# A change to a kernel

A Trainium2 kernel in Tile for eight cores. Each change is traced through the code before it is run; then its result is given, and at the end why.

## The inputs

From the reference program:

~~~python
D_MODEL = 2048
BATCH = 1
SEQ = 512
DEPTH = 2
CHUNK = 64
QBLOCK = 128
ATT_WIDTH = D_MODEL // 2
DIFF_HEAD_DIM = 64
DIFF_V_DIM = 2 * DIFF_HEAD_DIM
DIFF_HEADS = ATT_WIDTH // DIFF_V_DIM
SSM_WIDTH = D_MODEL // 2
SSM_HEAD_DIM = 64
SSM_HEADS = SSM_WIDTH // SSM_HEAD_DIM
SSM_GROUPS = 2
SSM_STATE = 128
CONV_WIDTH = 4
XBC_WIDTH = SSM_WIDTH + 2 * SSM_GROUPS * SSM_STATE
EVEN_IN = 4 * ATT_WIDTH + SSM_WIDTH + XBC_WIDTH + SSM_HEADS
POOL_WINDOWS = (2, 4, 8, 16)
POOL_WIDTH = D_MODEL
POOL_NGROUPS = len(POOL_WINDOWS)
POOL_GROUP = POOL_WIDTH // POOL_NGROUPS
N_EVEN = (DEPTH + 1) // 2
N_ODD = DEPTH // 2
DEEPNORM_ALPHA = (2.0 * DEPTH) ** 0.25
DEEPNORM_BETA = (8.0 * DEPTH) ** -0.25
LN_EPS = 1e-5
RMS_EPS = 1e-5
kernel_name = "hybrid_diffattn_ssd_pool_deepnorm"
F32 = jnp.float32
~~~

The reference program's inputs, by name, type and shape, before any split over the cores:

~~~text
x: bfloat16 [1, 512, 2048]
ev_w_in: bfloat16 [1, 2048, 6672]
ev_conv_w: bfloat16 [1, 4, 1536]
ev_conv_b: bfloat16 [1, 1536]
ev_dt_bias: bfloat16 [1, 16]
ev_a_log: bfloat16 [1, 16]
ev_d_skip: bfloat16 [1, 16]
ev_ssm_norm_g: bfloat16 [1, 1024]
ev_lambda_q1: bfloat16 [1, 64]
ev_lambda_k1: bfloat16 [1, 64]
ev_lambda_q2: bfloat16 [1, 64]
ev_lambda_k2: bfloat16 [1, 64]
ev_subln_g: bfloat16 [1, 128]
ev_w_out: bfloat16 [1, 2048, 2048]
od_w_in: bfloat16 [1, 2048, 4096]
od_w_grp: bfloat16 [1, 4, 512, 512]
od_b_grp: bfloat16 [1, 4, 512]
od_scale: bfloat16 [1, 2048]
od_w_out: bfloat16 [1, 2048, 2048]
ln_g: bfloat16 [2, 2048]
ln_b: bfloat16 [2, 2048]
~~~

## The kernel

This version passes the check below.

~~~python
import math
from contextlib import ExitStack
import ml_dtypes
import numpy as np
from concourse import bass, mybir
BF = mybir.dt.bfloat16
F32 = mybir.dt.float32
I32 = mybir.dt.int32
ACT = mybir.ActivationFunctionType
ALU = mybir.AluOpType
AX = mybir.AxisListType
NPBF = ml_dtypes.bfloat16
ALPHA = (2.0 * 2) ** 0.25
EPS = 1e-5
LAM_INIT = 0.8 - 0.6 * math.exp(0.0)
GROUPS = [list(range(8))]
ALL = "R p f -> S p R f"
def input_shard_spec():
    return {"x": (None, ("core_a", "core_b"), "hbm")}
def _bands():
    out = np.zeros((8, 128, 384), np.float32)
    s = np.arange(128)[:, None]
    d = np.arange(128)[None, :]
    for c in range(8):
        w = (2, 4, 8, 16)[c // 2]
        inside = ((d - s) >= 0) & ((d - s) < w)
        out[c, :, 0:128] = inside / np.minimum(d + 1, w) - (d == s)
        out[c, :, 128:256] = inside / w - (d == s)
        out[c, :, 256:384] = ((d + 128 - s) < w) / w
    return out.astype(NPBF)
def kernel(tc, ins, outs):
    with ExitStack() as stack:
        _kernel(tc, ins, outs[0], stack)
def _kernel(tc, ins, out, stack):
    nc = tc.nc
    sy, act, dve, g, pe = nc.sync, nc.scalar, nc.vector, nc.gpsimd, nc.tensor
    band_d = nc.inline_tensor(_bands(), name="cst_band")
    sb = stack.enter_context(tc.sbuf_pool(name="sb", bufs=1))
    wk = stack.enter_context(tc.sbuf_pool(name="wk", bufs=2))
    pp = stack.enter_context(tc.psum_pool(name="ps", bufs=8))
    stack.enter_context(tc.manual_schedule())
    def T(name, shape, dt=BF, tag=None):
        return sb.tile(shape, dt, name=name, tag=tag or name)
    def W(name, shape, dt=F32, tag=None):
        return wk.tile(shape, dt, name=name, tag=tag or name)
    def psum(shape, dt=F32):
        return pp.tile(shape, dt, name="bank")
    xl = T("xl", [128, 1024])
    for i in range(2):
        act.dma_start(out=xl[:, i * 512 : i * 512 + 512], in_=ins["x"][0, :, i * 512 : i * 512 + 512])
    crow = T("crow", [5, 1536])
    act.dma_start(out=crow[0:1], in_=ins["ev_conv_b"][0:1, :])
    act.dma_start(out=crow[1:5], in_=ins["ev_conv_w"][0])
    hpa = T("hpa", [128, 2, 16])
    act.dma_start(out=hpa[:, 0], in_=ins["ev_dt_bias"][0].partition_broadcast(128))
    act.dma_start(out=hpa[:, 1], in_=ins["ev_a_log"][0].partition_broadcast(128))
    ps_ = sy.partition_id()
    zero = T("zero", [128, 128])
    ones_f = T("ones_f", [128, 128], F32)
    ident = T("ident", [128, 128])
    tri_f = T("tri_f", [128, 128], F32)
    ident_f = T("ident_f", [128, 128], F32)
    ones_b = T("ones_b", [128, 2])
    mask_l = T("mask_l", [128, 128])
    mask_r = T("mask_r", [128, 64])
    prow = T("prow", [128, 2, 128])
    prow2 = T("prow2", [64, 128])
    warm = T("warm", [128, 1], F32)
    eps = T("eps", [128, 1], F32)
    qz = T("qz", [128, 2, 512])
    sel0 = T("sel0", [128, 512])
    xz = T("xz", [128, 4, 2, 128])
    ubc = T("ubc", [128, 516])
    uxs = T("uxs", [128, 516])
    dve.memset(zero[:], 0.0)
    dve.memset(ones_f[:], 1.0)
    dve.memset(prow[:], 0.0)
    dve.memset(warm[:], 0.0)
    for dst, op in ((ident, ALU.is_equal), (tri_f, ALU.is_ge), (ident_f, ALU.is_equal)):
        g.affine_select(
            out=dst[:], in_=ones_f[:], pattern=[[1, 128]], compare_op=op, fill=0.0, base=0, channel_multiplier=-1
        )
    dve.memset(prow2[:], 0.0)
    dve.memset(eps[:], EPS)
    dve.memset(ones_b[:, 0:1], 1.0)
    dve.memset(ones_b[:, 1:2], 1.0 / 128)
    scratch = psum([128, 128])
    def spin(n):
        for _ in range(n):
            pe.matmul(scratch[:], zero[:], zero[:], start=True, stop=True)
    act.preload_act_table_set("natural_log_exp_and_others")
    pv_ = dve.partition_id()
    win = ins["ev_w_in"][0].rearrange("(k p) c -> p k c", p=128)
    def wtile(name, off):
        return T(name, [128, 16, 128]), win[:, :, bass.ds(ps_ * 128 + off, 128)]
    def wload(pair, halves=False):
        t, src = pair
        for k in range(0, 16, 8 if halves else 16):
            e = k + (8 if halves else 16)
            sy.dma_start(out=t[:, k:e], in_=src[:, k:e])
        return t[:]
    px_w, pq_w, pk_w, pz_w, pv_w, pg_w = (
        wtile("w_xs", 5120), wtile("w_q", 0), wtile("w_k", 1024), wtile("w_z", 4096), wtile("w_v", 2048),
        wtile("w_g", 3072),
    )
    w_xs = wload(px_w)
    xg = T("xg", [128, 8, 1024], tag="g16")
    xt = T("xt", [128, 1024])
    with tc.collective(replica_groups=GROUPS, shared_outs=[xg[:]], sems=4) as cc:
        spin(8)
        for p in range(4):
            tp = psum([128, 256], BF)
            for j in range(2):
                k = 2 * p + j
                pe.transpose(tp[:, j * 128 : j * 128 + 128], xl[:, k * 128 : k * 128 + 128], ident[:])
            sl = slice(p * 256, p * 256 + 256)
            dve.tensor_copy(out=xt[:, sl], in_=tp[:])
            inc = cc.remote_dma_broadcast_einops(xg[:, :, sl], xt[:, sl], remote_sem=cc.sems[p], repeat=ALL)
            cc.wait_inc(cc.sems[p], inc, acquire=[xg[:, :, sl]])
    for i in range(2):
        dve.tensor_copy(out=prow[0:5, 0, i * 64 : i * 64 + 64], in_=crow[:, bass.ds(pv_ * 64 + 1024, 64)])
    dve.tensor_copy(out=prow[0:5, 1], in_=crow[:, bass.ds(pv_ * 128, 128)])
    hp = T("hp", [128, 2, 2])
    dve.tensor_copy(out=hp[:], in_=hpa[:, :, bass.ds(pv_ * 2, 2)])
    dve.memset(mask_l[:], 0.0)
    dve.memset(mask_l[0:1, 0:64], 1.0)
    dve.memset(mask_r[:], 0.0)
    dve.memset(mask_r[0:1, :], -1e30)
    dve.memset(qz[64:128, 0], 0.0)
    dve.memset(qz[0:64, 1], 0.0)
    dve.memset(sel0[:], 0.0)
    dve.memset(sel0[0:1, :], 0.5)
    dve.memset(xz[:, :, 0, 64:128], 0.0)
    dve.memset(xz[:, :, 1, 0:64], 0.0)
    dve.memset(ubc[:, 0:3], 0.0)
    dve.memset(uxs[:, 0:3], 0.0)
    pt_ = pe.partition_id()
    spin(24)
    xgv = xg[:].rearrange("p (t h) (k s) -> p t (h k) s", t=4, s=128)
    korder = [h * 8 + 2 * p + j for p in range(4) for h in range(2) for j in range(2)]
    wbd = T("wbd", [128, 16, 66])
    dve.tensor_copy(out=wbd[:, 0, 0:1], in_=xt[:, 1023:1024])
    sy.dma_start(out=wbd[:, :, 0:64], in_=win[:, :, bass.ds(ps_ * 64 + 6144, 64)])
    sy.dma_start(out=wbd[:, :, 64:66], in_=win[:, :, bass.ds(ps_ * 2 + 6656, 2)])
    w_z, w_g, w_q = wload(pz_w, True), wload(pg_w), wload(pq_w)
    def own(n, name, row):
        sy.dma_start(out=prow2[row : row + n // 128, :], in_=name.rearrange("(r p) -> r p", p=128))
    own(128, ins["ev_ssm_norm_g"][0, bass.ds(ps_ * 128, 128)], 0)
    own(128, ins["ev_subln_g"][0], 1)
    sy.dma_start(
        out=prow2[2:3, :].rearrange("o (h p) -> o h p", h=2),
        in_=ins["ev_d_skip"][0:1, bass.ds(ps_ * 2, 2)].unsqueeze(2).to_broadcast([1, 2, 64]),
    )
    for i, n in enumerate(("ev_lambda_q1", "ev_lambda_q2", "ev_lambda_k1", "ev_lambda_k2")):
        sy.dma_start(out=prow2[9 + i : 10 + i, 0:64], in_=ins[n][0:1, :])
    own(256, ins["ln_g"][0, bass.ds(ps_ * 256, 256)], 3)
    own(256, ins["od_b_grp"][0].rearrange("a b -> (a b)")[bass.ds(ps_ * 256, 256)], 5)
    own(256, ins["od_scale"][0, bass.ds(ps_ * 256, 256)], 7)
    own(2048, ins["ln_g"][0], 16)
    own(2048, ins["ln_b"][0], 32)
    bcg = T("bcg", [128, 8, 512], tag="g8a")
    ssg = T("ssg", [128, 8, 4], F32)
    yng = T("yng", [128, 2, 8, 256], tag="g8b")
    yag = T("yag", [128, 2, 8, 256], tag="g8c")
    rgg = [T(f"rgg{h}", [128, 8, 512]) for h in range(2)]
    stg = [T(f"stg{h}", [128, 8, 4], F32) for h in range(2)]
    st2 = ExitStack()
    cc2 = st2.enter_context(
        tc.collective(
            replica_groups=GROUPS, shared_outs=[t[:] for t in [bcg, ssg, yng, yag] + rgg + stg], sems=12
        )
    )
    def send(cc, i, dst, src):
        inc = cc.remote_dma_broadcast_einops(dst, src, remote_sem=cc.sems[i], repeat=ALL)
        cc.wait_inc(cc.sems[i], inc, acquire=[dst])
    def hi_lo(src, n, name):
        hi = T(name + "h", [128, n])
        lo = T(name + "l", [128, n])
        dve.tensor_copy(out=hi[:], in_=src)
        dve.tensor_tensor(lo[:], src, hi[:], ALU.subtract)
        return hi, lo
    def row_bcast(parts, n):
        dst = psum([128, n * 128])
        for t in range(n):
            for i, part in enumerate(parts):
                pe.matmul(
                    dst[:, t * 128 : t * 128 + 128],
                    part[:, t : t + 1].to_broadcast([128, 128]),
                    ident[:],
                    start=(i == 0),
                    stop=(i == 1),
                )
        return dst
    def rsqrt(src, n, name, scale=1.0):
        y = T(name + "y", [128, n], F32)
        act.activation(y[:], src, ACT.Ln, scale=scale, bias=eps[:])
        act.activation(y[:], y[:], ACT.Exp, scale=-0.5)
        return y
    def filler(w, order=range(16)):
        acc = psum([128, 512])
        def gen():
            for i, k in enumerate(order):
                yield pe.matmul(acc[:], w[:, k, :], xgv[:, :, k, :], start=(i == 0), stop=(i == 15))
        return acc, gen()
    def fill(it, n):
        for _ in range(n):
            next(it)
    px, f = filler(w_xs, korder)
    fill(f, 4)
    pcw = psum([128, 2, 128], BF)
    for c in range(2):
        pe.transpose(pcw[:, c], prow[:, c], ident[:])
    cwh = T("cwh", [128, 2, 8], F32)
    dve.tensor_scalar(cwh[:], pcw[:, :, 0:8], 0.5, None, ALU.mult)
    dg = T("dg", [128, 2, 4, 128])
    for c in range(2):
        for j in range(4):
            dve.tensor_scalar(dg[:, c, j], ident[:], cwh[:, c, 1 + j : 2 + j], None, ALU.mult)
    s8 = T("s8", [128, 8])
    dve.tensor_tensor(s8[:], ident[:, 0:8], ident[:, 8:16], ALU.add)
    dve.tensor_tensor(s8[:], s8[:], ident[:, 16:24], ALU.add)
    fill(f, 12)
    act.copy(out=uxs[:, 3:515], in_=px[:])
    spin(16)
    pbd = [psum([128, 66]) for _ in range(4)]
    for k in range(16):
        for t in range(4):
            pe.matmul(pbd[t][:], xgv[:, t, k, :], wbd[:, k, :], start=(k == 0), stop=(k == 15))
    bcs = T("bcs", [128, 4, 2, 64])
    for t in range(4):
        src = pbd[t][:, 0:64].unsqueeze(1).to_broadcast([128, 2, 64])
        if t % 2:
            act.copy(out=bcs[:, t], in_=src)
        else:
            dve.tensor_copy(out=bcs[:, t], in_=src)
    dts = T("dts", [128, 2, 4], F32)
    for t in range(4):
        dve.tensor_tensor(dts[:, :, t], pbd[t][:, 64:66], hp[:, 0], ALU.add)
    dta = T("dta", [128, 2, 4], F32)
    dve.scalar_tensor_tensor(dta[:], dts[:], -1.0, dts[:], ALU.mult, ALU.min)
    act.activation(dta[:], dta[:], ACT.Exp)
    ea = T("ea", [128, 2], F32)
    act.activation(ea[:], hp[:, 1], ACT.Exp)
    act.activation(dta[:], dta[:], ACT.Ln, bias=1.0)
    act.preload_act_table_set("exp_and_others")
    def conv_silu(upad, c, dst):
        acc = psum([128, 512])
        pe.matmul(acc[:], prow[:, c], sel0[:], start=True, stop=False)
        for j in range(4):
            pe.matmul(acc[:], dg[:, c, j], upad[:, j : j + 512], start=False, stop=(j == 3))
        th = W("th", [128, 512], tag="fb")
        act.activation(th[:], acc[:], ACT.Tanh)
        yield
        dve.scalar_tensor_tensor(dst, th[:], 1.0, acc[:], ALU.add, ALU.mult)
        yield
    pz, f = filler(w_z)
    fill(f, 2)
    xst = T("xst", [128, 512])
    cx = conv_silu(uxs, 1, xst[:])
    next(cx)
    tb = psum([128, 512], BF)
    for t in range(4):
        pe.transpose(tb[:, t * 128 : t * 128 + 128], bcs[:, t].rearrange("p a b -> p (a b)"), ident[:])
    dve.tensor_copy(out=ubc[:, 3:515], in_=tb[:])
    fill(f, 2)
    bcl = T("bcl", [128, 512])
    cv = conv_silu(ubc, 0, bcl[:])
    next(cv)
    dt = T("dt", [128, 2, 4], F32)
    dve.scalar_tensor_tensor(dt[:], dts[:], 0.0, dta[:], ALU.max, ALU.add)
    da = T("da", [128, 2, 4], F32)
    dve.tensor_tensor(da[:], dt[:], ea[:].unsqueeze(2).to_broadcast([128, 2, 4]), ALU.mult)
    fill(f, 2)
    pc = psum([128, 2, 4])
    pe.matmul(pc[:], tri_f[:], da[:], start=True, stop=False)
    for u in range(3):
        pe.matmul(
            pc[:, :, u + 1 : 4], ones_f[:], da[:, :, u : u + 1].to_broadcast([128, 2, 3 - u]), start=False, stop=(u == 2)
        )
    next(cv)
    send(cc2, 0, bcg[:], bcl[:])
    dve.tensor_copy(out=pk_w[0][:, 0, 0:1], in_=bcl[:, 0:1])
    w_k, w_v = wload(pk_w), wload(pv_w)
    next(cx)
    csn = T("csn", [128, 2, 4], F32)
    c3 = T("c3", [128, 128])
    res = T("res", [128, 2, 8], F32)
    csv = csn[:].rearrange("p h t -> p (h t)")
    dve.tensor_copy(out=csn[:], in_=pc[:])
    dve.memset(c3[:], 0.0)
    dve.tensor_copy(out=c3[:, 0:8], in_=csv)
    dve.tensor_tensor(res[:, 0], csv, c3[:, 0:8], ALU.subtract)
    dve.tensor_copy(out=c3[:, 8:16], in_=res[:, 0])
    dve.tensor_tensor(res[:, 1], res[:, 0], c3[:, 8:16], ALU.subtract)
    dve.tensor_copy(out=c3[:, 16:24], in_=res[:, 1])
    fill(f, 10)
    zth = W("zth", [128, 512])
    act.activation(zth[:], pz[:], ACT.Tanh, scale=0.5)
    pga, f = filler(w_g)
    fill(f, 4)
    pc3 = psum([128, 128], BF)
    pe.transpose(pc3[:], c3[:], ident[:])
    c3t = T("c3t", [128, 128])
    dve.tensor_copy(out=c3t[:], in_=pc3[:])
    tx = psum([128, 4, 128], BF)
    for t in range(4):
        pe.transpose(tx[:, t], xst[:, t * 128 : t * 128 + 128], ident[:])
    sz = T("sz", [128, 512])
    dve.scalar_tensor_tensor(sz[:], zth[:], 1.0, pz[:], ALU.add, ALU.mult)
    for h in range(2):
        dve.tensor_copy(out=xz[:, :, h, h * 64 : h * 64 + 64], in_=tx[:, :, h * 64 : h * 64 + 64])
    fill(f, 2)
    prs = []
    for h in range(2):
        pr = psum([128, 512])
        for t in range(4):
            i = 4 * h + t
            pe.matmul(
                pr[:, t * 128 : t * 128 + 128],
                s8[:, i : i + 1].to_broadcast([128, 128]),
                c3t[:],
                start=True,
                stop=True,
            )
        prs.append(pr)
    fill(f, 10)
    eh = []
    def decay_rows(h):
        rh = prs[h]
        ef = T(f"e{h}", [128, 2560])
        e = ef[:, 0:2048].rearrange("p (t f) -> p t f", t=4)
        ed = ef[:].rearrange("p (t f) -> p t f", t=4)[:, :, 0:128]
        dd = W("dd", [128, 4, 128], tag="fb")
        for t in range(4):
            lo = t * 128
            dve.tensor_scalar(dd[:, t], rh[:, lo : lo + 128], csn[:, h, t : t + 1], 0.0, ALU.subtract, ALU.max)
        for t in range(3):
            lo = t * 128 + 128
            act.activation(e[:, t, lo:512], rh[:, lo:512], ACT.Exp, bias=csn[:, h, t : t + 1], scale=-1.0)
        act.activation(ed, dd[:], ACT.Exp, scale=-1.0)
        g.affine_select(
            out=ed, in_=ed, pattern=[[0, 4], [1, 128]], compare_op=ALU.is_ge, fill=0.0, base=0, channel_multiplier=-1
        )
        eh.append(e)
    decay_rows(0)
    bcm = T("bcm", [128, 2, 512])
    bcv = bcg[:].rearrange("p (a r) f -> p a r f", a=2)
    grp = (pv_ // 4) * 2
    dve.tensor_copy(out=bcm[0:64], in_=bcv[0:64, :, bass.ds(grp, 1), :].rearrange("p a r f -> p a (r f)"))
    dve.tensor_copy(out=bcm[64:128], in_=bcv[64:128, :, bass.ds(grp + 1, 1), :].rearrange("p a r f -> p a (r f)"))
    gth = W("gth", [128, 512], tag="zth")
    act.activation(gth[:], pga[:], ACT.Tanh, scale=0.5)
    act.preload_act_table_set("natural_log_exp_and_others")
    decay_rows(1)
    sg = T("sg", [128, 512])
    dve.scalar_tensor_tensor(sg[:], gth[:], 1.0, pga[:], ALU.add, ALU.mult)
    pq, f = filler(w_q)
    fill(f, 4)
    band = T("band", [128, 3, 128])
    sy.dma_start(out=band[:].rearrange("p a b -> p (a b)"), in_=band_d[bass.ds(ps_, 1)][0])
    rows = T("rows", [128, 4, 256])
    for i, n in enumerate(("ln_g", "ln_b")):
        for l in range(2):
            sy.dma_start(out=rows[:, 2 * l + i], in_=ins[n][l, bass.ds(ps_ * 256, 256)].partition_broadcast(128))
    mycols = bass.ds(ps_ * 256, 256)
    wo = T("wo", [128, 16, 256])
    sy.dma_start(out=wo[:], in_=ins["ev_w_out"][0].rearrange("(r p) c -> p r c", p=128)[:, :, mycols])
    wi2 = ins["od_w_in"][0].rearrange("(k p) c -> p k c", p=128)
    wv2 = T("wv2", [128, 16, 256])
    wg2 = T("wg2", [128, 16, 256])
    wgr = T("wgr", [128, 4, 256])
    wo2 = T("wo2", [128, 16, 256])
    wgf = ins["od_w_grp"][0].rearrange("g (k p) d -> g p k d", p=128)
    def late_load(dst, src, gate):
        dve.tensor_copy(out=dst[:, 0, 0:1], in_=gate)
        sy.dma_start(out=dst[:], in_=src)
    sy.dma_start(out=wv2[:], in_=wi2[:, :, mycols])
    sy.dma_start(out=wg2[:], in_=wi2[:, :, bass.ds(ps_ * 256 + 2048, 256)])
    gm = [psum([128, 512]) for _ in range(3)]
    gv = [gm[0][:], gm[1][:, 0:384], gm[2][:, 0:256], gm[1][:, 384:512]]
    for t in range(4):
        lo = t * 128
        pe.matmul(gv[t], bcm[:, 0, lo : lo + 128], bcm[:, 1, lo:512], start=True, stop=True)
    def scores(i):
        w = (i + 1) * 128
        res = []
        for mp in range(2):
            sc = psum([128, 512])
            pe.matmul(sc[:, 0:w], qz[:, mp, i * 128 : w], kt[:, 0:w], start=True, stop=False)
            pe.matmul(sc[:, w - 64 : w], mask_l[:], mask_r[:], start=False, stop=True)
            res.append(sc)
        return res
    def soft(i, sc):
        w = (i + 1) * 128
        sums = T(f"sums{i}", [128, 2], F32)
        nmx = T(f"nmx{i}", [128, 2], F32)
        prob = [W(f"prob{mp}", [128, 512], BF) for mp in range(2)]
        def top(mp):
            dve.tensor_reduce(nmx[:, mp : mp + 1], sc[mp][:, 0:w], AX.X, ALU.max, negate=True)
        def exp(mp):
            act.activation(
                prob[mp][:, 0:w], sc[mp][:, 0:w], ACT.Exp, bias=nmx[:, mp : mp + 1], accum_out=sums[:, mp : mp + 1]
            )
        return sums, prob, top, exp
    def diags(sums):
        dve.reciprocal(sums[:], sums[:])
        d = W("diag", [128, 2, 128], BF)
        dve.tensor_scalar(d[:, 0], ident[:], sums[:, 0:1], None, ALU.mult)
        dve.tensor_scalar(d[:, 1], ident[:], sums[:, 1:2], lam[:, 2:3], ALU.mult, ALU.mult)
        return d
    at = T("at", [128, 4, 512])
    def flip(i, prob, d):
        w = (i + 1) * 128
        pt = psum([128, 4, 128])
        for j in range(i + 1):
            for mp in range(2):
                pe.matmul(pt[:, j], prob[mp][:, j * 128 : j * 128 + 128], d[:, mp], start=(mp == 0), stop=(mp == 1))
        if i % 2:
            act.copy(out=at[:, 0 : i + 1, i * 128 : w], in_=pt[:, 0 : i + 1])
        else:
            dve.tensor_copy(out=at[:, 0 : i + 1, i * 128 : w], in_=pt[:, 0 : i + 1])
    m = [T(f"m{h}", [128, 4, 512]) for h in range(2)]
    def decay(h):
        for t in range(4):
            lo = t * 128
            dve.scalar_tensor_tensor(
                m[h][:, t, lo:512], gv[t], dt[:, h, t : t + 1], eh[h][:, t, lo:512], ALU.mult, ALU.mult
            )
    decay(0)
    fill(f, 6)
    ppr = psum([128, 64], BF)
    pe.transpose(ppr[:], prow2[:], ident[0:64, 0:64])
    prm = T("prm", [128, 64], F32)
    dve.tensor_copy(out=prm[:], in_=ppr[:])
    gbc = T("gbc", [128, 2, 16])
    dve.tensor_copy(out=gbc[:].rearrange("p a k -> p (a k)"), in_=prm[:, 16:48])
    lam = T("lam", [128, 4], F32)
    lt = T("lt", [128, 2], F32)
    osg = T("osg", [128, 1], F32)
    dve.tensor_tensor(lt[:], prm[:, 9:11], prm[:, 11:13], ALU.mult)
    dve.tensor_scalar(osg[:], prm[:, 1:2], 0.5 * (1.0 - LAM_INIT), None, ALU.mult)
    dve.tensor_scalar(sg[:], sg[:], osg[:], None, ALU.mult)
    decay(1)
    fill(f, 6)
    act.mul(out=qz[0:64, 0], in_=pq[0:64], mul=0.125)
    act.mul(out=qz[64:128, 1], in_=pq[64:128], mul=0.125)
    pk, f = filler(w_k)
    fill(f, 8)
    pl_ = psum([128, 2])
    pe.matmul(pl_[:], ones_f[:], lt[:], start=True, stop=True)
    act.activation(lam[:, 0:2], pl_[:], ACT.Exp)
    dve.tensor_tensor(lam[:, 2:3], lam[:, 1:2], lam[:, 0:1], ALU.subtract)
    dve.tensor_scalar(lam[:, 2:3], lam[:, 2:3], -LAM_INIT, None, ALU.add)
    py = psum([128, 512])
    for h in range(2):
        for t in range(4):
            lo = t * 128
            pe.matmul(
                py[:, lo:512], xz[:, t, h], m[h][:, t, lo:512], start=(h == 0 and t == 0), stop=(h == 1 and t == 3)
            )
    fill(f, 8)
    y1 = W("y1", [128, 512], tag="fa")
    dve.scalar_tensor_tensor(y1[:], xst[:], prm[:, 2:3], py[:], ALU.mult, ALU.add)
    y2 = T("y2", [128, 512], F32)
    dve.scalar_tensor_tensor(y2[:], y1[:], 0.5, sz[:], ALU.mult, ALU.mult)
    ysq = W("sq", [128, 512], BF)
    act.activation(ysq[:], y2[:], ACT.Square)
    kt = T("kt", [128, 512])
    dve.tensor_copy(out=kt[:], in_=pk[:])
    pv4 = [psum([128, 2, 128]) for _ in range(2)]
    v_sb = T("v_sb", [128, 4, 128])
    def v_rows(t):
        for i, k in enumerate(korder):
            yield pe.matmul(pv4[t // 2][:, t % 2], xgv[:, t, k, :], w_v[:, k, :], start=(i == 0), stop=(i == 15))
    fill(v_rows(0), 16)
    sc0 = scores(0)
    pss = psum([128, 4])
    for t in range(4):
        pe.matmul(pss[:, t : t + 1], ysq[:, t * 128 : t * 128 + 128], ones_b[:, 0:1], start=True, stop=True)
    ssl = T("ssl", [128, 4], F32)
    dve.tensor_copy(out=ssl[:], in_=pss[:])
    send(cc2, 1, ssg[:], ssl[:])
    late_load(wo2, ins["od_w_out"][0].rearrange("(k p) c -> p k c", p=128)[:, :, mycols], ssl[:, 0:1])
    sy.dma_start(out=wgr[:], in_=wgf[bass.ds(ps_ // 2, 1), :, :, bass.ds((ps_ % 2) * 256, 256)][0])
    augw = T("augw", [128, 512], tag="ubc")
    augm = T("augm", [128, 512], tag="uxs")
    g.memset(augw[:], 0.0)
    g.memset(augm[:], 0.0)
    sc1 = scores(1)
    s0 = soft(0, sc0)
    s1 = soft(1, sc1)
    for st_ in (s0, s1):
        for mp in range(2):
            st_[2](mp)
            st_[3](mp)
    fill(v_rows(1), 16)
    sc2 = scores(2)
    d0 = diags(s0[0])
    s2 = soft(2, sc2)
    s2[2](0)
    s2[3](0)
    vr = v_rows(2)
    fill(vr, 8)
    flip(0, s0[1], d0)
    fill(vr, 8)
    srs = T("srs", [128, 4], F32)
    ssv = ssg[:].rearrange("p r c -> p (r c)")[:, bass.ds((pv_ // 4) * 16, 16)].rearrange("p (r c) -> p c r", c=4)
    dve.tensor_reduce(srs[:], ssv, AX.X, ALU.add)
    srr = rsqrt(srs[:], 4, "srs", 1.0 / 512)
    d1 = diags(s1[0])
    s2[2](1)
    s2[3](1)
    act.copy(out=v_sb[:, 0:2], in_=pv4[0][:])
    flip(1, s1[1], d1)
    srp = hi_lo(srr[:], 4, "srs")
    sc3 = scores(3)
    prb = row_bcast(srp, 4)
    yn = T("yn", [128, 512])
    for h in range(2):
        c = slice(h * 256, h * 256 + 256)
        dve.scalar_tensor_tensor(yn[:, c], y2[:, c], prm[:, 0:1], prb[:, c], ALU.mult, ALU.mult)
        send(cc2, 2 + h, yng[:, h], yn[:, c])
    pcs = psum([128, 4, 2])
    def col_sums():
        for j, w in enumerate((wv2, wv2, wg2, wg2)):
            c0 = (j % 2) * 128
            for k in range(16):
                yield pe.matmul(pcs[:, j], w[:, k, c0 : c0 + 128], gbc[:, :, k], start=(k == 0), stop=(k == 15))
    cs = col_sums()
    vr = v_rows(3)
    ya = T("ya", [128, 512])
    def att_out(h):
        c = slice(h * 256, h * 256 + 256)
        po = psum([128, 256])
        for i in (2 * h, 2 * h + 1):
            for j in range(i + 1):
                pe.matmul(
                    po[:, (i % 2) * 128 : (i % 2) * 128 + 128],
                    v_sb[:, j],
                    at[:, j, i * 128 : i * 128 + 128],
                    start=(j == 0),
                    stop=(j == i),
                )
        osq = W("sq", [128, 256], BF)
        act.activation(osq[:], po[:], ACT.Square)
        og = W("og", [128, 256], tag="fb")
        dve.tensor_tensor(og[:], po[:], sg[:, c], ALU.mult)
        yield
        pms = psum([128, 2])
        for t in range(2):
            pe.matmul(pms[:, t : t + 1], osq[:, t * 128 : t * 128 + 128], ones_b[:, 1:2], start=True, stop=True)
        orp = hi_lo(rsqrt(pms[:], 2, f"ors{h}")[:], 2, f"ors{h}")
        yield
        pors = row_bcast(orp, 2)
        dve.tensor_tensor(ya[:, c], og[:], pors[:], ALU.mult)
        send(cc2, 4 + h, yag[:, h], ya[:, c])
        yield
    oa, ob = att_out(0), att_out(1)
    def mixed(n, m):
        for _ in range(n):
            fill(vr, 1)
            fill(cs, m)
    mixed(4, 2)
    next(oa)
    d2 = diags(s2[0])
    s3 = soft(3, sc3)
    mixed(4, 2)
    next(oa)
    for mp in range(2):
        s3[2](mp)
        s3[3](mp)
    mixed(8, 2)
    flip(2, s2[1], d2)
    next(oa)
    fill(cs, 16)
    act.copy(out=v_sb[:, 2:4], in_=pv4[1][:])
    d3 = diags(s3[0])
    fill(cs, 16)
    csb = T("csb", [128, 4, 2], F32)
    dve.tensor_copy(out=csb[:], in_=pcs[:])
    caug = T("caug", [128, 4, 4])
    dve.tensor_copy(out=caug[:, :, 0:1], in_=csb[:, :, 0:1])
    dve.tensor_copy(out=caug[:, :, 2:3], in_=csb[:, :, 0:1])
    dve.tensor_tensor(caug[:, :, 1:2], csb[:, :, 0:1], caug[:, :, 0:1], ALU.subtract)
    def aug_rows():
        pw = psum([128, 512], BF)
        for j in range(4):
            pe.transpose(pw[0:3, j * 128 : j * 128 + 128], caug[:, j, 0:3], ident[:])
        dve.tensor_copy(out=augw[0:3, :], in_=pw[0:3, :])
    xgt = xg[:].rearrange("p (t h) f -> p t (h f)", t=4)
    pr1 = [[psum([128, 256]) for _ in range(2)] for _ in range(2)]
    def wo_ssm(h, ct, rs):
        for r in rs:
            pe.matmul(
                pr1[h][ct][:],
                wo[:, 8 + r, ct * 128 : ct * 128 + 128],
                yng[:, h, r],
                start=(r == 0),
                stop=False,
            )
    wo_ssm(0, 0, range(8))
    flip(3, s3[1], d3)
    wo_ssm(0, 1, range(8))
    next(ob)
    rbf = T("rbf", [128, 2, 512], tag="xt")
    rg = T("rg", [128, 2, 2, 256], tag="xl")
    rsq = T("rsq", [128, 2, 512], tag="y2")
    def stats(h):
        pst = psum([128, 2, 2])
        for t in range(2):
            for i, src in enumerate((rbf, rsq)):
                for ct in range(2):
                    lo = (2 * h + t) * 128
                    pe.matmul(
                        pst[:, i, t : t + 1], src[:, ct, lo : lo + 128], ones_b[:, 0:1], start=(ct == 0), stop=(ct == 1)
                    )
        stl = T(f"stl{h}", [128, 4], F32)
        dve.tensor_copy(out=stl[:], in_=pst[:].rearrange("p a t -> p (a t)"))
        return stl
    def out_proj(h, ct):
        c = slice(h * 256, h * 256 + 256)
        for r in range(8):
            pe.matmul(pr1[h][ct][:], wo[:, r, ct * 128 : ct * 128 + 128], yag[:, h, r], start=False, stop=(r == 7))
        dve.scalar_tensor_tensor(
            rbf[:, ct, c].rearrange("p (t s) -> p t s", t=2),
            xgt[:, 2 * h : 2 * h + 2, bass.ds(pv_ * 256 + ct * 128, 128)],
            ALPHA,
            pr1[h][ct][:].rearrange("p (t s) -> p t s", t=2),
            ALU.mult,
            ALU.add,
        )
        dve.tensor_scalar(rg[:, h, ct], rbf[:, ct, c], prm[:, 3 + ct : 4 + ct], None, ALU.mult)
        send(cc2, 6 + 2 * h + ct, rgg[h][:, :, ct * 256 : ct * 256 + 256], rg[:, h, ct])
        act.activation(rsq[:, ct, c], rbf[:, ct, c], ACT.Square)
    out_proj(0, 0)
    next(ob)
    out_proj(0, 1)
    next(ob)
    aug_rows()
    stl = [stats(0)]
    send(cc2, 10, stg[0][:], stl[0][:])
    wo_ssm(1, 0, range(8))
    wo_ssm(1, 1, range(8))
    ga = T("ga", [128, 2, 256], F32, tag="m1")
    x1a = T("x1a", [128, 4, 256], F32, tag="e0")
    def res_rows(t):
        ptr = psum([128, 2, 128], BF)
        for ct in range(2):
            pe.transpose(ptr[:, ct], rbf[:, ct, t * 128 : t * 128 + 128], ident[:])
        act.copy(out=x1a[:, t], in_=ptr[:].rearrange("p a b -> p (a b)"))
    pv2 = {}
    def v_proj(t, cts=range(2)):
        h, j = t // 2, t % 2
        if 0 in cts:
            pv2[t] = psum([128, 256])
        for ct in cts:
            for r in range(8):
                pe.matmul(
                    pv2[t][:],
                    rgg[h][:, r, ct * 256 + j * 128 : ct * 256 + j * 128 + 128],
                    wv2[:, 2 * r + ct, :],
                    start=(ct == 0 and r == 0),
                    stop=False,
                )
    v_proj(0, [0])
    v_proj(1, [0])
    out_proj(1, 0)
    out_proj(1, 1)
    def moments(src, n, name):
        sm = T(name + "s", [128, 2 * n], F32)
        dve.tensor_reduce(sm[:], src.rearrange("p r c -> p c r"), AX.X, ALU.add)
        sq = T(name + "q", [128, n], F32)
        mu = T(name + "m", [128, n], F32)
        dve.scalar_tensor_tensor(sq[:], sm[:, 0:n], 1.0 / 2048, sm[:, 0:n], ALU.mult, ALU.mult)
        dve.tensor_scalar(mu[:], sm[:, 0:n], 1.0 / 2048, None, ALU.mult)
        dve.tensor_tensor(sm[:, n : 2 * n], sm[:, n : 2 * n], sq[:], ALU.max)
        dve.tensor_tensor(sq[:], sm[:, n : 2 * n], sq[:], ALU.subtract)
        return mu[:], rsqrt(sq[:], n, name, 1.0 / 2048)
    vs = T("vs", [128, 4, 256], tag="qz")
    rsb = T("rsb", [128, 512], F32, tag="f2k")
    mom = []
    def ln1(h):
        mu, rs = moments(stg[h][:], 2, f"m1{h}")
        mom.append((mu, rs))
        maug = T(f"maug{h}", [128, 2, 4])
        mneg = T(f"mneg{h}", [128, 2, 1], F32)
        dve.tensor_scalar(mneg[:, :, 0], mu, -1.0, None, ALU.mult)
        dve.tensor_copy(out=maug[:, :, 0:1], in_=mneg[:])
        dve.tensor_copy(out=maug[:, :, 1:2], in_=mneg[:])
        dve.tensor_tensor(maug[:, :, 2:3], mneg[:], maug[:, :, 0:1], ALU.subtract)
        return maug, hi_lo(rs[:], 2, f"rs{h}")
    def ln1_rows(h, maug, rsp):
        c = slice(h * 256, h * 256 + 256)
        pm = psum([128, 256], BF)
        for j in range(2):
            pe.transpose(pm[0:3, j * 128 : j * 128 + 128], maug[:, j, 0:3], ident[:])
        dve.tensor_copy(out=augm[0:3, c], in_=pm[0:3, :])
        pr = row_bcast(rsp, 2)
        act.copy(out=rsb[:, c], in_=pr[:])
    def v_finish(t):
        j, rs = t % 2, mom[t // 2][1]
        pe.matmul(pv2[t][:], augm[:, t * 128 : t * 128 + 128], augw[:, 0:256], start=False, stop=True)
        if j:
            act.activation(vs[:, t], pv2[t][:], ACT.Copy, scale=rs[:, j : j + 1])
        else:
            dve.tensor_scalar(vs[:, t], pv2[t][:], rs[:, j : j + 1], None, ALU.mult)
    gb = T("gb", [128, 2], F32)
    hsc = T("hsc", [128, 2], F32)
    dve.tensor_scalar(gb[:], csb[:, 2:4, 1], 0.5, None, ALU.mult)
    dve.tensor_scalar(hsc[:], prm[:, 7:9], 0.5, None, ALU.mult)
    dve.tensor_scalar(ga[:], rows[:, 0:2], ALPHA, None, ALU.mult)
    pl = T("pl", [128, 2, 2, 256], tag="bcm")
    def pool(h):
        for c in range(2):
            pb = psum([128, 256])
            for j in range(2):
                t = 2 * h + j
                o = pb[:, j * 128 : j * 128 + 128]
                pe.matmul(
                    o, vs[:, t, c * 128 : c * 128 + 128], band[:, 0 if t == 0 else 1], start=True, stop=(t == 0)
                )
                if t:
                    pe.matmul(o, vs[:, t - 1, c * 128 : c * 128 + 128], band[:, 2], start=False, stop=True)
            if c:
                act.copy(out=pl[:, h, c], in_=pb[:])
            else:
                dve.tensor_copy(out=pl[:, h, c], in_=pb[:])
        send(cc3, h, plg[h][:], pl[:, h].rearrange("p a b -> p (a b)"))
    def g_proj(h, c):
        c0 = h * 256
        pgg = psum([128, 256])
        for ct in range(2):
            for r in range(8):
                pe.matmul(
                    pgg[:],
                    wg2[:, 2 * r + ct, c * 128 : c * 128 + 128],
                    rgg[h][:, r, ct * 256 : ct * 256 + 256],
                    start=(ct == 0 and r == 0),
                    stop=False,
                )
        pe.matmul(pgg[:], augw[:, 256 + c * 128 : 384 + c * 128], augm[:, c0 : c0 + 256], start=False, stop=True)
        return pgg
    def g_post(h, pgg, c):
        c0 = h * 256
        gp = W("gp", [128, 256], tag="fa")
        dve.tensor_tensor(gp[:], pgg[:], rsb[:, c0 : c0 + 256], ALU.mult)
        th = W("gt", [128, 256], tag="fb")
        act.activation(th[:], gp[:], ACT.Tanh, scale=0.5, bias=gb[:, c : c + 1])
        return gp, th
    yy = T("yy", [128, 2, 2, 256])
    def group(h, c):
        pf_ = plg[h][:].rearrange("p r f -> p (r f)")
        pm = psum([128, 256])
        for k in range(4):
            pe.matmul(
                pm[:],
                wgr[:, k, c * 128 : c * 128 + 128],
                pf_[:, bass.ds((pt_ // 2) * 1024 + k * 256, 256)],
                start=(k == 0),
                stop=(k == 3),
            )
        m_ = W("mm", [128, 256], tag="zth")
        dve.tensor_scalar(m_[:], pm[:], prm[:, 5 + c : 6 + c], hsc[:, c : c + 1], ALU.add, ALU.mult)
        return m_
    def gate(h, c, m_, gpt):
        gp, th = gpt
        dve.scalar_tensor_tensor(m_[:], gp[:], csb[:, 2 + c, 1:2], m_[:], ALU.add, ALU.mult)
        dve.scalar_tensor_tensor(yy[:, h, c], th[:], 1.0, m_[:], ALU.add, ALU.mult)
        send(cc3, 2 + 2 * h + c, yyg[:, h, :, c * 256 : c * 256 + 256], yy[:, h, c])
    def residual(h):
        mu, rs = mom[h]
        for j in range(2):
            t = 2 * h + j
            dve.scalar_tensor_tensor(
                x1a[:, t], x1a[:, t], mu[:, j : j + 1], ga[:, 0], ALU.subtract, ALU.mult
            )
            dve.scalar_tensor_tensor(x1a[:, t], x1a[:, t], rs[:, j : j + 1], ga[:, 1], ALU.mult, ALU.add)
    l0 = ln1(0)
    v_proj(0, [1])
    stl.append(stats(1))
    send(cc2, 11, stg[1][:], stl[1][:])
    st2.close()
    st3 = ExitStack()
    plg = [T(f"plg{h}", [128, 8, 512], tag=("g8a", "g8b")[h]) for h in range(2)]
    yyg = T("yyg", [128, 2, 8, 512], tag="g16")
    fsg = [T(f"fsg{t}", [128, 8, 2], F32) for t in range(4)]
    fg = [T(f"fg{t}", [128, 8, 256], tag=("w_xs", "w_z", "w_q", "w_k")[t]) for t in range(4)]
    cc3 = st3.enter_context(
        tc.collective(
            replica_groups=GROUPS,
            shared_outs=[t[:] for t in plg + [yyg] + fsg + fg],
            sems=14,
        )
    )
    v_proj(1, [1])
    ln1_rows(0, *l0)
    v_finish(0)
    v_finish(1)
    res_rows(0)
    res_rows(1)
    p00 = g_proj(0, 0)
    pool(0)
    v_proj(2)
    l1 = ln1(1)
    act.preload_act_table_set("exp_and_others")
    g00 = g_post(0, p00, 0)
    res_rows(2)
    res_rows(3)
    residual(0)
    v_proj(3)
    ln1_rows(1, *l1)
    v_finish(2)
    v_finish(3)
    pool(1)
    m00 = group(0, 0)
    gate(0, 0, m00, g00)
    m01 = group(0, 1)
    g01 = g_post(0, g_proj(0, 1), 1)
    gate(0, 1, m01, g01)
    residual(1)
    g10 = g_post(1, g_proj(1, 0), 0)
    m10 = group(1, 0)
    gate(1, 0, m10, g10)
    m11 = group(1, 1)
    g11 = g_post(1, g_proj(1, 1), 1)
    gate(1, 1, m11, g11)
    act.preload_act_table_set("natural_log_exp_and_others")
    r2all = T("r2", [128, 4, 256], F32, tag="e1")
    finall = T("fin", [128, 4, 256], tag="m0")
    def final(t):
        h, j = t // 2, t % 2
        pf = psum([128, 256])
        for ct in range(2):
            for r in range(8):
                pe.matmul(
                    pf[:],
                    yyg[:, h, r, ct * 256 + j * 128 : ct * 256 + j * 128 + 128],
                    wo2[:, 2 * r + ct, :],
                    start=(ct == 0 and r == 0),
                    stop=(ct == 1 and r == 7),
                )
        r2 = r2all[:, t]
        fs = T(f"fs{t}", [128, 2], F32)
        dve.scalar_tensor_tensor(r2, pf[:], 1.0, x1a[:, t], ALU.mult, ALU.add, accum_out=fs[:, 0:1])
        junk = W("sq", [128, 512], BF)
        act.activation(junk[:, 0:256], r2, ACT.Square, accum_out=fs[:, 1:2])
        send(cc3, 6 + t, fsg[t][:], fs[:])
        return r2
    def store(t, r2):
        mu2, rs2 = moments(fsg[t][:], 1, f"m2{t}")
        nrm = W("nrm", [128, 256], tag="fa")
        dve.scalar_tensor_tensor(nrm[:], r2, mu2, rows[:, 2], ALU.subtract, ALU.mult)
        fin = finall[:, t]
        dve.scalar_tensor_tensor(fin, nrm[:], rs2[:], rows[:, 3], ALU.mult, ALU.add)
        send(cc3, 10 + t, fg[t][:], fin)
        sy.dma_start(out=out[0, t * 128 : t * 128 + 128].rearrange("p (r f) -> p r f", r=8), in_=fg[t][:])
    r20 = final(0)
    r21 = final(1)
    store(0, r20)
    r22 = final(2)
    store(1, r21)
    r23 = final(3)
    store(2, r22)
    store(3, r23)
    st3.close()
~~~

## The check

Each version is built for the chip and then run in the instruction-level simulator with its race detector on. The run must end, and the outputs must be finite and agree with the reference within bounds. A version can fail by a data race, a semaphore race, a deadlock, NaN or inf, wrong values, a read of memory that it has not written, or a refusal by the build. The simulator fills memory that was never written with NaN and refuses most reads of bytes that still belong to an earlier tile. Tile gives a tile its slot at its first write; tiles of one tag take their slots in the order in which the code first writes them, while other ready work may be reordered; a deadlock over slots is found when the kernel is built. The race detector takes semaphore waits and drains, with what follows from them, as order. Queue order serves between TensorE's matmuls and transposes, except in the row-tile case below; on another engine it does not order a compute instruction's write after an earlier compute instruction's read, whatever the distance. It also counts as data races, when nothing orders them, two engines on one PSUM bank and 32-partition quadrant, reads included; two matmuls from different row tiles of one tiling mode into one bank and quadrant; and two Pool instructions in which different Q7 cores both read or both write the same 16 partitions, the cores being counted from each operand's start partition. A wait on an engine's compute instruction covers its earlier compute instructions. Most reads of SBUF or PSUM bytes last written under another tensor's name are refused, padding included.

## Change 1, to the kernel above

~~~diff
--- before.py
+++ after.py
@@ -3,6 +3,8 @@
 import ml_dtypes
 import numpy as np
 from concourse import bass, mybir
+from concourse.libnrt import CoreAddress, get_dma_mask_from_physical
+from concourse.replica_groups import logical_to_physical_core_id
 BF = mybir.dt.bfloat16
 F32 = mybir.dt.float32
 I32 = mybir.dt.int32
@@ -672,9 +674,13 @@
         sq = T(name + "q", [128, n], F32)
         mu = T(name + "m", [128, n], F32)
         dve.scalar_tensor_tensor(sq[:], sm[:, 0:n], 1.0 / 2048, sm[:, 0:n], ALU.mult, ALU.mult)
-        dve.tensor_scalar(mu[:], sm[:, 0:n], 1.0 / 2048, None, ALU.mult)
-        dve.tensor_tensor(sm[:, n : 2 * n], sm[:, n : 2 * n], sq[:], ALU.max)
-        dve.tensor_tensor(sq[:], sm[:, n : 2 * n], sq[:], ALU.subtract)
+        if n == 1:
+            dve.scalar_tensor_tensor(sq[:], sm[:, 1:2], sq[:], sq[:], ALU.max, ALU.subtract)
+            dve.tensor_scalar(mu[:], sm[:, 0:n], 1.0 / 2048, None, ALU.mult)
+        else:
+            dve.tensor_scalar(mu[:], sm[:, 0:n], 1.0 / 2048, None, ALU.mult)
+            dve.tensor_tensor(sm[:, n : 2 * n], sm[:, n : 2 * n], sq[:], ALU.max)
+            dve.tensor_tensor(sq[:], sm[:, n : 2 * n], sq[:], ALU.subtract)
         return mu[:], rsqrt(sq[:], n, name, 1.0 / 2048)
     vs = T("vs", [128, 4, 256], tag="qz")
     rsb = T("rsb", [128, 512], F32, tag="f2k")
@@ -825,6 +831,26 @@
     g11 = g_post(1, g_proj(1, 1), 1)
     gate(1, 1, m11, g11)
     act.preload_act_table_set("natural_log_exp_and_others")
+    def to_first(i, dst, src):
+        cs_ = cc3.sems[i]
+        def phys(core, arm):
+            return logical_to_physical_core_id(core, arm.node_id_4)
+        for arm in tc.SwitchCoreId([mybir.EngineType.Pool], n=128):
+            rank = arm.logical % 8
+            first = arm.logical - rank
+            to = phys(first, arm)
+            addr = CoreAddress.from_physical(to)
+            cc3.remote_dma(
+                dst[:, rank],
+                src,
+                remote_sem=cs_,
+                pid=addr.pnc,
+                routing_id=addr.rid,
+                dma_engine_mask=get_dma_mask_from_physical(phys(arm.logical, arm), to),
+            )
+            if rank == 0:
+                inc = sum(get_dma_mask_from_physical(phys(first + r, arm), to).bit_count() for r in range(8))
+                cc3.wait_inc(cs_, inc, acquire=[dst])
     r2all = T("r2", [128, 4, 256], F32, tag="e1")
     finall = T("fin", [128, 4, 256], tag="m0")
     def final(t):
@@ -843,23 +869,34 @@
         fs = T(f"fs{t}", [128, 2], F32)
         dve.scalar_tensor_tensor(r2, pf[:], 1.0, x1a[:, t], ALU.mult, ALU.add, accum_out=fs[:, 0:1])
         junk = W("sq", [128, 512], BF)
-        act.activation(junk[:, 0:256], r2, ACT.Square, accum_out=fs[:, 1:2])
+        if t == 3:
+            dve.scalar_tensor_tensor(junk[:, 0:256], r2, 1.0, r2, ALU.mult, ALU.mult, accum_out=fs[:, 1:2])
+        else:
+            act.activation(junk[:, 0:256], r2, ACT.Square, accum_out=fs[:, 1:2])
         send(cc3, 6 + t, fsg[t][:], fs[:])
-        return r2
+        return r2, fs
     def store(t, r2):
         mu2, rs2 = moments(fsg[t][:], 1, f"m2{t}")
         nrm = W("nrm", [128, 256], tag="fa")
         dve.scalar_tensor_tensor(nrm[:], r2, mu2, rows[:, 2], ALU.subtract, ALU.mult)
         fin = finall[:, t]
         dve.scalar_tensor_tensor(fin, nrm[:], rs2[:], rows[:, 3], ALU.mult, ALU.add)
-        send(cc3, 10 + t, fg[t][:], fin)
-        sy.dma_start(out=out[0, t * 128 : t * 128 + 128].rearrange("p (r f) -> p r f", r=8), in_=fg[t][:])
-    r20 = final(0)
-    r21 = final(1)
+        to_first(10 + t, fg[t][:], fin)
+    def write(t):
+        with tc.If(ps_ == 0):
+            sy.dma_start(out=out[0, t * 128 : t * 128 + 128].rearrange("p (r f) -> p r f", r=8), in_=fg[t][:])
+    r20, _ = final(0)
+    r21, _ = final(1)
     store(0, r20)
-    r22 = final(2)
+    r22, _ = final(2)
     store(1, r21)
-    r23 = final(3)
+    r23, fs3 = final(3)
+    after = T("after", [128, 2], F32)
+    sy.dma_start(out=after[:], in_=fs3[:])
+    write(0)
     store(2, r22)
+    write(1)
     store(3, r23)
+    write(2)
+    write(3)
     st3.close()
~~~

### Trace

1. The diff in order.
 - Imports: `CoreAddress`, `get_dma_mask_from_physical`, `logical_to_physical_core_id`.
 - `moments`: for `n == 1`, one `scalar_tensor_tensor` replaces the max and the subtract; it touches `sm` [128,2], `sq` [128,1] and `mu` [128,1].
 - `to_first`: a Pool switch over core ids; it uses `cc3.sems[10..13]` and `fg[t][:, rank]`, [128,256].
 - `final`: for t = 3 the square moves from ScalarE to VectorE, touching `junk` (tag `sq`), `r2` and `fs[:, 1:2]`; `fs` is also returned.
 - `store`: `send` becomes `to_first`, and the output DMA moves into `write`.
 - `write`: the output DMA under `tc.If(ps_ == 0)`.
 - Tail: a new tile `after`, filled by DMA from `fs3`; the four writes are interleaved with the stores.

2. `moments`, n = 1. `sm` holds the sum in column 0 and the sum of squares in column 1. The first line gives sq = sum/2048 * sum. The old path made sm1 = max(sm1, sq), then sq = sm1 - sq. The new line, `scalar_tensor_tensor(sq[:], sm[:, 1:2], sq[:], sq[:], ALU.max, ALU.subtract)`, is (sm1 max sq) - sq, the same number. Is the in-place output a hazard? There is one element per partition, and the output address is the element being read, so no later element is overwritten early. The pointer scalar is fp32 [128,1], a form the Trainium skill gives for VectorE, and every operand starts at partition 0. `sq` as a scalar straight after its write needs a semaphore, since the skill's VectorE page says the drain does not make a same-engine read-after-write safe; Tile tracks that dependence from the operands. `mu` still reads column 0, which nothing changes. Does a later line use the clamped `sm` column? `rsqrt` reads only `sq`. Closed. The n = 2 calls from `ln1` keep the old lines.

3. `final`, t = 3. `dve.scalar_tensor_tensor(junk[:, 0:256], r2, 1.0, r2, ALU.mult, ALU.mult, accum_out=fs[:, 1:2])`. Both tensor inputs are SBUF fp32 from partition 0, so no quadrant difference exists. The output is bf16 SBUF; the accumulator output is fp32. Could the low-precision check refuse it? The accumulated destination is `F32`; only the discarded elementwise result is bf16, as in the activation it replaces. Could the accumulation multiply rather than add? The call above it has op1 = add and does not separate the two meanings. The Trainium skill describes the VectorE accumulator as serving a fused reduce and does not state that op1 selects the fold. No printed line establishes a product fold, so this remains a small value risk.

4. `junk` at t = 3. Tag `sq` has two slots; users alternate through `ysq`, two `osq`, then four `junk` tiles. The fourth takes the slot whose previous writer was ScalarE at t = 1. That tile has no reader, and its release orders the VectorE write after the ScalarE one. `fs3` columns 0 and 1 are both written by VectorE before `send(cc3, 9, ...)`. Closed.

5. `to_first` indices. For logical core 5: rank = 5, first = 0, destination `fg[t][:, 5]`, [128,256] against `fin` [128,256]. For logical 0: rank 0 writes its own slice 0. For logical 127: rank 7, first 120. The eight slices 0..7 are disjoint, so no two senders share bytes. The old broadcast laid out R as the second dimension, and the output view `"p (r f) -> p r f", r=8` expects the same. Layout unchanged.

6. Semaphore counts. Each sender uses `get_dma_mask_from_physical(phys(arm.logical, arm), to)`. The receiver sums `get_dma_mask_from_physical(phys(first + r, arm), to).bit_count()` for r = 0..7. The two expressions agree sender by sender, self included, if every engine in the mask posts one increment. The Trainium skill explains that participating engines finish independently and post the completion, which fits a bit count. The remote call's body is not printed. Does another increment meet this wait? Index 10 + t is used once per t; `send` uses 0..9 and the collective has 14. Cores 1..7 receive nothing on sems 10..13 and wait for nothing there. Closed on the printed lines.

7. Is there a cycle? Core 0's Pool waits in store(0) for eight sends. Cores 1..7 issue theirs after their own `fin` for t = 0, which needs `fsg[0]`; every core broadcast that in final(0), before store(0). Final(2) follows store(0), and store(0) does not need it. For t = 3, `fsg[3]` is sent by all in final(3), before store(2). Cores 1..7 never wait on core 0's receipt. No cycle.

8. Does `sy` block? `after` waits for `fs3`, which depends on final(3) and not on any write. Then write(0) waits for the acquire of `fg[0]`. No later compute needs an SP instruction. `after` is a new 8-byte-per-partition tile, written once and never read; growth is negligible.

9. `write` on core 0. `fg[t]` bytes arrive from eight cores under the name `fg{t}`; `wait_inc(cs_, inc, acquire=[dst])` covers all of `dst`, and the DMA comes later in code order. On cores 1..7 the read is skipped, so the unwritten `fg` there is not read. The condition uses `ps_`, the SP register, and the body holds one SP DMA. The slots of `w_xs`, `w_z`, `w_q` and `w_k` are still claimed by cc3 as `shared_outs` on every core, so early arrival is covered by that entry as before.

10. Output on cores 1..7: now never written. Does the check compare every core's `out`? The printed text has no output specification, so nothing here shows a comparison of those copies. This is the largest uncertainty. The full [512,2048] result is complete on core 0.

11. Weighing. No printed line yields an unordered access, a mismatched count or a cycle. The riskiest new access is core 0's read of `fg[t]`, closed by the summed `wait_inc` with `acquire=[dst]`. Remaining doubts are output collection from core 0 alone, the builder's treatment of a wait inside a switch arm, and the small value risk of step 3. The forecast is a pass.

Verdict before the run: it passes the check (chance of passing: 66 in 100).

### Result

The version passed the check.

## Why change 1 passed

A near version read memory that it had not written, or went out of bounds:

~~~text
concourse.bass_interp.WorkerFailure: Worker process crashed during simulation: 2 (exit code 1), 5 (exit code 1), 6 (exit code 1), 7 (exit code 1), 8 (exit code 1)
Worker 2 raised RuntimeError: Attempt to read data for sbuf tensor fg0_1169 (id: 159) accessed memory that's potentially conflicting with
- w_xs_148 (line 45, id: 26)
(The other workers' errors are in this exception's `raised`, and on stderr.)
~~~

From that version to this one:

~~~diff
--- before.py
+++ after.py
@@ -675,7 +675,11 @@
         mu = T(name + "m", [128, n], F32)
         dve.scalar_tensor_tensor(sq[:], sm[:, 0:n], 1.0 / 2048, sm[:, 0:n], ALU.mult, ALU.mult)
-        dve.tensor_scalar(mu[:], sm[:, 0:n], 1.0 / 2048, None, ALU.mult)
-        dve.tensor_tensor(sm[:, n : 2 * n], sm[:, n : 2 * n], sq[:], ALU.max)
-        dve.tensor_tensor(sq[:], sm[:, n : 2 * n], sq[:], ALU.subtract)
+        if n == 1:
+            dve.scalar_tensor_tensor(sq[:], sm[:, 1:2], sq[:], sq[:], ALU.max, ALU.subtract)
+            dve.tensor_scalar(mu[:], sm[:, 0:n], 1.0 / 2048, None, ALU.mult)
+        else:
+            dve.tensor_scalar(mu[:], sm[:, 0:n], 1.0 / 2048, None, ALU.mult)
+            dve.tensor_tensor(sm[:, n : 2 * n], sm[:, n : 2 * n], sq[:], ALU.max)
+            dve.tensor_tensor(sq[:], sm[:, n : 2 * n], sq[:], ALU.subtract)
         return mu[:], rsqrt(sq[:], n, name, 1.0 / 2048)
     vs = T("vs", [128, 4, 256], tag="qz")
@@ -866,7 +870,10 @@
         dve.scalar_tensor_tensor(r2, pf[:], 1.0, x1a[:, t], ALU.mult, ALU.add, accum_out=fs[:, 0:1])
         junk = W("sq", [128, 512], BF)
-        act.activation(junk[:, 0:256], r2, ACT.Square, accum_out=fs[:, 1:2])
+        if t == 3:
+            dve.scalar_tensor_tensor(junk[:, 0:256], r2, 1.0, r2, ALU.mult, ALU.mult, accum_out=fs[:, 1:2])
+        else:
+            act.activation(junk[:, 0:256], r2, ACT.Square, accum_out=fs[:, 1:2])
         send(cc3, 6 + t, fsg[t][:], fs[:])
-        return r2
+        return r2, fs
     def store(t, r2):
         mu2, rs2 = moments(fsg[t][:], 1, f"m2{t}")
@@ -876,12 +883,20 @@
         dve.scalar_tensor_tensor(fin, nrm[:], rs2[:], rows[:, 3], ALU.mult, ALU.add)
         to_first(10 + t, fg[t][:], fin)
-        sy.dma_start(out=out[0, t * 128 : t * 128 + 128].rearrange("p (r f) -> p r f", r=8), in_=fg[t][:])
-    r20 = final(0)
-    r21 = final(1)
+    def write(t):
+        with tc.If(ps_ == 0):
+            sy.dma_start(out=out[0, t * 128 : t * 128 + 128].rearrange("p (r f) -> p r f", r=8), in_=fg[t][:])
+    r20, _ = final(0)
+    r21, _ = final(1)
     store(0, r20)
-    r22 = final(2)
+    r22, _ = final(2)
     store(1, r21)
-    r23 = final(3)
+    r23, fs3 = final(3)
+    after = T("after", [128, 2], F32)
+    sy.dma_start(out=after[:], in_=fs3[:])
+    write(0)
     store(2, r22)
+    write(1)
     store(3, r23)
+    write(2)
+    write(3)
     st3.close()
~~~

The weakest place is the output DMA's read of `fg[t][:]`. `to_first` sends all eight slices to the core whose `rank` is 0, so on the other seven ranks nothing writes `fg`. Its tiles take the slots of `w_xs`, `w_z`, `w_q` and `w_k`, and there the bytes remain the old weights'.

The near version already had `to_first`, but issued `sy.dma_start(... in_=fg[t][:])` on every core. Worker 2's message names exactly that: a read of `fg0` conflicting with `w_xs`. Only worker 2's text is printed; the other four listed workers likely failed alike. No wait could have helped: the count is announced in the rank 0 arm, and by the settled facts the join pads the other arms up to it, so a later reader proceeds over bytes nobody wrote.

`with tc.If(ps_ == 0):` in `write` keeps this right, because it leaves the read to the receiving core. On that core `cc3.wait_inc(cs_, inc, acquire=[dst])` holds the read until the summed count has come.

In the kernel before the change the same unconditional read was safe, because `send(cc3, 10 + t, fg[t][:], fin)` broadcast to every core. The deciding rule comes from the check's statement and the message: most reads of SBUF or PSUM bytes last written under another tensor's name are refused, as the near version's read of `fg0` was. A chip run is not run.

The trace in hindsight. Step 9 decided it: the read is skipped on cores 1..7, and on core 0 the acquire covers all of `dst`.

Step 7 is false in "Core 0's Pool waits in store(0) for eight sends": by the settled facts this `wait_inc` executes nothing, and later accesses to `fg[t]` wait. Its finding of no cycle stands.

Step 6 is false in "wait for nothing there": the count is padded at the join on the other cores too, and every announced count is waited for at the kernel's end.

The pass settles, for the simulator, step 10's doubt about output from one core and step 3's about the accumulator. Step 6 rested on the unprinted body of the remote call for one increment per masked engine; the pass bears that count out.

To carry over. When a broadcast is narrowed to one receiving core, check that every later read of the destination is limited to that core, above all where the tile reuses an earlier tile's slot; a count padded at the join does not show that bytes were written.
